# A change to a kernel

A Trainium2 kernel in Tile for eight cores. Each change is traced through the code before it is run; then its result is given, and at the end why.

## The inputs

From the reference program:

~~~python
D_MODEL = 1024
BATCH = 1
SEQ = 256
DEPTH = 2
GRID_W = 64
CTX_LEN = 256
MIX_WIDTH = 2 * D_MODEL
SSD_WIDTH = D_MODEL
SSD_HEAD_DIM = 64
SSD_HEADS = SSD_WIDTH // SSD_HEAD_DIM
SSD_GROUPS = 2
SSD_HPG = SSD_HEADS // SSD_GROUPS
SSD_STATE = 128
SSD_CHUNK = 128
CONV_K = 3
CONV_CH = SSD_WIDTH + 2 * SSD_GROUPS * SSD_STATE
GLA_HEADS = 4
GLA_V_WIDTH = MIX_WIDTH - SSD_WIDTH
GLA_K_WIDTH = GLA_V_WIDTH // 2
GLA_DK = GLA_K_WIDTH // GLA_HEADS
GLA_DV = GLA_V_WIDTH // GLA_HEADS
GLA_GATE_RANK = 16
GLA_GATE_NORM = 16.0
GLA_CHUNK = 64
D_FF = 4 * D_MODEL
EPS = 1e-6
IN_COLS = (2 * SSD_WIDTH + 2 * SSD_GROUPS * SSD_STATE + 2 * SSD_HEADS
           + 2 * GLA_K_WIDTH + 2 * GLA_V_WIDTH + 2 * GLA_GATE_RANK)
kernel_name = 'hybrid_ssd_gla_prefix_dit_block'
_drawn_inputs = setup_float32
def setup_float32(seed: int = 0) -> dict:
    key = jax.random.key(0)
    ks = jax.random.split(key, 24)
    D = D_MODEL
    f32 = jnp.float32
    def nrm(k, shape, scale):
        return jax.random.normal(k, shape, f32) * scale
    dt0 = jnp.exp(jax.random.uniform(ks[10], (DEPTH, 2, SSD_HEADS), f32)
                  * (math.log(0.1) - math.log(0.001)) + math.log(0.001))
    return {
        'x': nrm(ks[0], (BATCH, SEQ, D), 1.0),
        'c': nrm(ks[1], (BATCH, D), 1.0),
        'ctx': nrm(ks[2], (BATCH, CTX_LEN, D), 1.0),
        'c_ctx': nrm(ks[3], (D,), 1.0),
        'w_ada': nrm(ks[4], (DEPTH, D, 6 * D), 0.5 * D ** -0.5),
        'b_ada': nrm(ks[5], (DEPTH, 6 * D), 0.02),
        'norm1_g': 1.0 + nrm(ks[6], (DEPTH, D), 0.02),
        'w_in': nrm(ks[7], (DEPTH, D, IN_COLS), D ** -0.5),
        'conv_w': nrm(ks[8], (DEPTH, CONV_K, CONV_K, CONV_CH), 1.0 / CONV_K),
        'conv_b': nrm(ks[9], (DEPTH, CONV_CH), 0.02),
        'dt_bias': dt0 + jnp.log(-jnp.expm1(-dt0)),
        'a_log': jnp.log(jax.random.uniform(ks[11], (DEPTH, 2, SSD_HEADS), f32, minval=1.0, maxval=16.0)),
        'd_skip': 1.0 + nrm(ks[12], (DEPTH, 2, SSD_HEADS), 0.02),
        'ssd_norm_g': 1.0 + nrm(ks[13], (DEPTH, SSD_WIDTH), 0.02),
        'gla_w2': nrm(ks[14], (DEPTH, 2, GLA_GATE_RANK, GLA_K_WIDTH), GLA_GATE_RANK ** -0.5),
        'gla_b2': nrm(ks[15], (DEPTH, 2, GLA_K_WIDTH), 0.02),
        'gla_norm_g': 1.0 + nrm(ks[16], (DEPTH, GLA_DV), 0.02),
        'w_out': nrm(ks[17], (DEPTH, MIX_WIDTH, D), MIX_WIDTH ** -0.5),
        'norm2_g': 1.0 + nrm(ks[18], (DEPTH, D), 0.02),
        'w_ff1': nrm(ks[19], (DEPTH, D, D_FF), D ** -0.5),
        'w_ff2': nrm(ks[20], (DEPTH, D_FF, D), D_FF ** -0.5),
        'final_norm_g': 1.0 + nrm(ks[21], (D,), 0.02),
    }
def setup_float32(seed=0):
    import zlib
    import numpy as np
    out = dict(_drawn_inputs(seed))
    spreads = {}
    factors = {'norm1_g': 4.978,
     'conv_b': 26.261,
     'd_skip': 200.0,
     'ssd_norm_g': 52.018,
     'gla_b2': 8.0,
     'gla_norm_g': 26.95,
     'norm2_g': 12.348,
     'final_norm_g': 20.732}
    for name, (base, spread) in spreads.items():
        noise = np.random.default_rng([zlib.crc32(name.encode()), seed]).standard_normal(out[name].shape)
        drawn = base * np.exp(spread * noise) if base else spread * noise
        out[name] = __import__('jax').numpy.asarray(drawn.astype(out[name].dtype))
    for name, factor in factors.items():
        out[name] = (out[name] * factor).astype(out[name].dtype)
    return out
def setup_inputs():
    return {k: jnp.asarray(v).astype(jnp.bfloat16) for k, v in setup_float32(0).items()}
~~~

## The kernel

This version passes the check below. Parts that the changes do not touch are left out, as marked.

~~~python
import numpy as np
import ml_dtypes
from concourse import mybir
import concourse.bass as bass
BF = mybir.dt.bfloat16
F32 = mybir.dt.float32
U8 = mybir.dt.uint8
AF = mybir.ActivationFunctionType
OP = mybir.AluOpType
AX = mybir.AxisListType
G8 = [list(range(8))]
EPS = 1e-6
# ... lines 13 to 30 left out
def _consts():
    rm = np.ones((128, 256), np.float32)
    rm[:, ::64] = 0.0
    p = np.arange(128)
    im = (p[:, None] % 64 == np.arange(64)[None, :]).astype(np.float32)
    ident = np.eye(128, dtype=np.float32)
    ones = np.ones((128, 128), np.float32)
    ms = np.zeros((128, 2, 64), np.float32)
    j = p[:, None] % 64
# ... lines 40 to 53 stand in the diff
    s[axis] = n
    return a.broadcast_to(s)
def kernel(tc, ins, outs):
    nc = tc.nc
    V, S_, P_, T_ = nc.vector, nc.scalar, nc.gpsimd, nc.tensor
    out = outs[0]
    NOSYNC = mybir.DependencyInfo(mybir.DependencyClass.NoSync, mybir.DependencyReason.DATA)
    def after(a, b, why):
        tc.add_manual_dep(a.ins, b.ins.name, NOSYNC, reason=why)
    last_mm = {}
    def mm(t, o, lhsT, rhs, start, stop):
        i = T_.matmul(o, lhsT, rhs, start=start, stop=stop, skip_group_check=True)
        if id(t) in last_mm:
# ... lines 67 to 73 stand in the diff
            tc.psum_pool(name="ps", bufs=1) as pp:
        def PT(shape, dt, name):
            return per.tile(shape, dt, name=name, tag=name)
        cur = {"s": 0}
        OWN = ("raw", "xbc", "actC", "zr", "ug", "pay", "rec", "Hb", "Sb")
        def WT(shape, dt, name):
            nb = int(np.prod(shape[1:])) * (4 if dt == F32 else 2)
            if name.startswith(OWN):
                return wk.tile(shape, dt, name=name, tag=name, bufs=1)
            if nb <= 512:
                return wk.tile(shape, dt, name=name, tag=name, bufs=2)
            tag, b = ("k1", 7) if nb <= 1024 else ("k2", 4) if nb <= 2048 else ("k4", 2)
            tag += str(cur["s"])
            return wk.tile(shape, dt, name=name, tag=tag, bufs=b)
        def PS(name, dt=F32, small=False, shape=(128, 512)):
            tag, b = ("psm", 1) if small else ("ps0", 3) if cur["s"] == 0 else ("ps1", 4)
            return pp.tile(list(shape), dt, name=name, tag=tag, bufs=b)
        pid = nc.sync.partition_id()
        SYNC = mybir.DependencyInfo(mybir.DependencyClass.Sync, mybir.DependencyReason.DATA)
        def hold(i, prev):
            tc.add_manual_dep(i.ins, prev.ins.name, SYNC, reason="paced load")
# ... lines 95 to 102 stand in the diff
        nc.sync.dma_start(out=csr[:, 1:2], in_=ins["c_ctx"][:].unsqueeze(1), allow_slow_non_contiguous=True)
# ... lines 104 to 120 stand in the diff
        def load_ada(l, part):
            lo, hi, tg = (0, 2048, "wadaA") if part == 0 else (2048, 6144, "wadaB")
            wada[l, part] = PT([128, hi - lo], BF, tg)
            for c0 in range(lo, hi, 2048):
                i = nc.sync.dma_start(out=wada[l, part][:, c0 - lo:c0 - lo + 2048], in_=ins["w_ada"][l, :, c0:c0 + 2048])
                lastload.append(i)
        pid = nc.sync.partition_id()
        load_ada(0, 0)
        P_.dma_start(out=rows1[0:96, :], in_=ins["b_ada"][:, :].rearrange("l (k p) -> (l k) p", p=128))
        P_.dma_start(out=rows1[96:112, :], in_=ins["norm1_g"][:, :].rearrange("l (k p) -> (l k) p", p=128))
        P_.dma_start(out=rows1[112:128, :], in_=ins["norm2_g"][:, :].rearrange("l (k p) -> (l k) p", p=128))
        nc.sync.dma_start(out=rows3[0:18, :], in_=ins["conv_w"][:, :, :, bass.ds(pid * 128, 128)].rearrange("l a b n -> (l a b) n"))
        offg = (pid // 4) * 128
        nc.sync.dma_start(out=rows3[18:54, :],
                          in_=ins["conv_w"][:, :, :, 1024:1536].rearrange("l a b (t n) -> t (l a b) n", t=2)[:, :, bass.ds(offg, 128)])
        nc.sync.dma_start(out=rows2[12:14, :], in_=ins["conv_b"][:, bass.ds(pid * 128, 128)])
# ... lines 137 to 162 stand in the diff
                if n == "dt":
                    for d in range(2):
                        j = nc.sync.dma_start(out=wdt[l][:, :, d, :], in_=src[:, :, bass.ds(pid * 2 + 2560 + 16 * d, 2)],
# ... lines 166 to 173 stand in the diff
                else:
                    if n in ("B", "C"):
                        off = (pid // 4) * 128 + SEC[n]
                    elif n in ("q", "k"):
                        off = (pid // 2) * 128 + SEC[n]
                    else:
                        off = pid * 128 + SEC[n]
                    j = nc.sync.dma_start(out=win[l][IDX[n]][:], in_=src[:, :, bass.ds(off, 128)])
                if held:
                    hold(j, held)
# ... lines 184 to 209 left out
        def allgather(dst, src, pat, stream, sizes=None):
            with tc.collective(replica_groups=G8, shared_outs=[dst[:]], sems=1, stream=stream) as cc:
                (rs,) = cc.sems
                inc = cc.remote_dma_broadcast_einops(dst[:], src[:], remote_sem=rs, repeat=pat, sizes=sizes)
                cc.wait_inc(rs, inc, acquire=[dst[:]])
        def alltoall(pairs, stream):
            with tc.collective(replica_groups=G8, shared_outs=[d[:] for d, _ in pairs], sems=1, stream=stream) as cc:
                (rs,) = cc.sems
                inc = 0
                for d, sr in pairs:
                    inc += cc.remote_dma_broadcast_einops(d[:], sr[:], remote_sem=rs, rearrange="R p S f -> S p R f")
                cc.wait_inc(rs, inc, acquire=[d[:] for d, _ in pairs])
        def transp(rows, n, name, dt=F32):
            ps = PS("psT", BF, shape=(128, 128))
            T_.transpose(ps[:, 0:n], rows[0:n, :], ident[0:n, 0:n])
            t = PT([128, n], dt, name)
            V.tensor_copy(out=t[:], in_=ps[:, 0:n])
            return t
        epsd = PT([128, 1], F32, "epsd")
# ... lines 229 to 237 stand in the diff
        def TA(out, in_, func, **kw):
            kind = KIND[func]
            if tab["kind"] != kind:
                ld = S_.preload_act_table_set(SETN[kind])
                for f in tab["ops"]:
                    after(ld, f, "act table phase")
                if tab["load"] is not None:
                    after(ld, tab["load"], "act table phase")
                tab.update(kind=kind, load=ld, ops=[])
            i = S_.activation(out=out, in_=in_, func=func, **kw)
            after(i, tab["load"], "act table phase")
            tab["ops"].append(i)
            return i
        cs = PT([128, 2], BF, "cs")
        TA(out=cs[:], in_=csr[:], func=AF.Silu)
        xsq = WT([64, 1024], BF, "xsq")
        xss = PT([64, 1], F32, "xss")
        V.scalar_tensor_tensor(out=xsq[:], in0=xt[:], scalar=1.0, in1=xt[:], op0=OP.mult, op1=OP.mult, accum_out=xss[:])
        xln = PT([64, 1], F32, "xln")
        TA(out=xln[:], in_=xss[:], func=AF.Ln, scale=1.0 / 1024, bias=epsd[0:64, :])
        xrs = PT([64, 1], F32, "xrs")
        TA(out=xrs[:], in_=xln[:], func=AF.Exp, scale=-0.5)
        xh = WT([64, 1024], BF, "xh")
        V.tensor_scalar(out=xh[:], in0=xt[:], scalar1=xrs[:], scalar2=None, op0=OP.mult)
        psh = PS("psh", BF, shape=(128, 8, 64))
        for k in range(8):
            T_.transpose(psh[:, k, :], xh[:, k * 128:(k + 1) * 128], ident[0:64, 0:64])
        ugn, us = [], []
        for s in range(2):
            u = WT([128, 8 * 32], BF, "nu")
            iu = V.tensor_copy(out=u[:].rearrange("p (k t) -> p k t", k=8), in_=psh[:, :, 32 * s:32 * s + 32])
            us.append((u, iu))
        def ug_gather(s):
            ug = WT([128, 8, 256], BF, "ug%d" % s)
# ... lines 272 to 280 stand in the diff
        for k in range(8):
            T_.transpose(psx[:, k, :], xt[:, k * 128:(k + 1) * 128], ident[0:64, 0:64])
        mod = [PT([128, 6, 8, 2], F32, f"mod{l}") for l in range(2)]
        def ada(l, part, key, mid=None):
            n = 16 if part == 0 else 32
            ps = PS("psada", small=True)
            for t in range(n):
                mm(ps, ps[:, 2 * t:2 * t + 2], wada[l, part][:, t * 128:(t + 1) * 128], cs[:], True, True)
# ... lines 289 to 294 left out
            c0, c1 = (0, 2) if part == 0 else (2, 6)
# ... lines 296 to 312 left out
        for s in range(2):
            for k in range(8):
                sc, sh_ = gsc[0, 0][:, k, 1 - s:2 - s], mod[0][:, 0, k, 1 - s:2 - s]
                if k % 8 in (1, 4, 6):
                    S_.activation(out=ugn[s][:, k, :], in_=ugn[s][:, k, :], func=AF.Identity, scale=sc, bias=sh_)
                else:
                    V.tensor_scalar(out=ugn[s][:, k, :], in0=ugn[s][:, k, :], scalar1=sc, scalar2=sh_, op0=OP.mult, op1=OP.add)
        p3 = transp(rows3, 54, "p3")
        p2 = transp(rows2, 22, "p2")
# ... lines 322 to 345 stand in the diff
            S_.activation(out=sq[:], in_=h[:], func=AF.Square)
            ps = PS("psn", small=True)
            for k in range(8):
                mm(ps, ps[:, 0:32], ones, sq[:, k, :], k == 0, k == 7)
            ln = WT([128, 32], F32, "nln")
            TA(out=ln[:], in_=ps[:, 0:32], func=AF.Ln, scale=1.0 / 1024, bias=epsd[:])
            rs = WT([128, 32], F32, "nrs")
            TA(out=rs[:], in_=ln[:], func=AF.Exp, scale=-0.5)
            return rs
        def norm_mod(s, l, which, key):
# ... lines 356 to 365 left out
            ug = WT([128, 8, 256], BF, "ug%d" % s)
            allgather(ug, u, "R p (k t) -> S p k (R t)", s, dict(k=8))
            return ug
        def kview(ug, k):
            return ug[:, k, :]
        TAPS = {0: [4, 3, 5], 1: [4, 0, 1, 2, 3, 5, 6, 7, 8]}
        def proj(l, ug, name, ps, off):
            o = ps[:, off:off + 256]
            for k in range(8):
                mm(ps, o, win[l][IDX[name]][:, k, :], kview(ug, k), k == 0, k == 7)
        def phaseA(l, s, ug, full):
            cur["s"] = s
# ... lines 378 to 385 stand in the diff
                i = nc.any.tensor_copy(out=raw[:, t, :], in_=ps[:, 0:256])
                if t == 0:
                    r["first"] = i
            for t, n in enumerate(names):
                ps = PS("pscv")
# ... lines 391 to 395 left out
                for i, tap in enumerate(taps):
                    dr, dc = tap // 3 - 1, tap % 3 - 1
                    r0, r1 = max(0, -dr), nr - max(0, dr)
                    c0, c1 = max(0, -dc), ncol - max(0, dc)
# ... lines 400 to 412 stand in the diff
                proj(l, ug, "z", ps, 0)
                proj(l, ug, "r", ps, 256)
                (TA(out=zr[:].rearrange("p a t -> p (a t)"), in_=ps[:], func=AF.Silu))
                r["zr"] = zr
# ... lines 417 to 434 stand in the diff
                mm(psg, og_, wga[l][:, k, :], kview(ug, k), k == 0, k == 7)
            gab = WT([32, 256], BF, "gab")
            nc.any.tensor_copy(out=gab[:], in_=psg[0:32, 0:256])
            psl = PS("psla")
            for d in range(2):
# ... lines 440 to 460 stand in the diff
                proj(l, ug, "q", psk, 256)
            kq = WT([128, 512], BF, "kq")
            if full:
                nc.any.tensor_copy(out=kq[:], in_=psk[:])
            else:
                nc.any.tensor_copy(out=kq[:, 0:256], in_=psk[:, 0:256])
            kb = kq[:, 0:256]
            psv = PS("psv")
            for m in range(2):
# ... lines 470 to 530 stand in the diff
                    last = s == 0 and i == 3
                    Hn = WT([128, 128], F32, "H%d%d" % (d, last))
                    if H is None:
                        V.tensor_copy(out=Hn[:], in_=pss[:, c * 128:(c + 1) * 128])
# ... lines 535 to 541 stand in the diff
                    H = Hn
                    if i + 1 < 4:
                        entry[d][cs_[d][i + 1]] = Hb
                    if last:
                        fin[d] = (Hn, Hb)
            bl = WT([128, 2, 4], F32, "bl")
            bcu4 = bcu[:].rearrange("p d (c i) -> p d c i", i=64)
# ... lines 549 to 551 left out
            TA(out=gdec[:], in_=bl[:], func=AF.Exp, scale=-1.0 / 16)
            dd = WT([128, 2, 256], F32, "gdd")
            P_.tensor_tensor(out=dd[:].rearrange("p d (c i) -> p (d c) i", i=64),
                             in0=bc(bl[:].rearrange("p d c -> p (d c)"), 2, 64),
                             in1=bcu[:].rearrange("p d (c i) -> p (d c) i", i=64), op=OP.subtract)
            ee = WT([128, 2, 256], BF, "gee")
            TA(out=ee[:], in_=dd[:], func=AF.Exp, scale=-1.0 / 16)
            ke = WT([128, 2, 256], BF, "gke")
            V.tensor_tensor(out=ke[:], in0=bc(kb, 1, 2), in1=ee[:], op=OP.mult)
            pskt = PS("pskt", BF)
            for d in range(2):
                for m in range(2):
                    T_.transpose(pskt[:, (d * 2 + m) * 128:(d * 2 + m + 1) * 128], ke[:, d, m * 128:(m + 1) * 128], ident)
            keT = WT([128, 2, 2, 128], BF, "keT")
            nc.any.tensor_copy(out=keT[:].rearrange("p d m n -> p (d m n)"), in_=pskt[:])
            gentry = {0: {}, 1: {}}
# ... lines 568 to 575 stand in the diff
                    last = s == 0 and i == 3
                    Hn = WT([128, 128], F32, "S%d%d" % (d, last))
                    if H is None:
                        V.tensor_copy(out=Hn[:], in_=psu[:, c * 128:(c + 1) * 128])
                    else:
                        V.scalar_tensor_tensor(out=Hn[:], in0=H[:], scalar=gdec[:, d, c:c + 1],
                                               in1=psu[:, c * 128:(c + 1) * 128], op0=OP.mult, op1=OP.add)
                    Hb = WT([128, 128], BF, "Sb%d%d%d" % (d, i, s))
                    P_.tensor_copy(out=Hb[:], in_=Hn[:])
                    H = Hn
                    if i + 1 < 4:
                        gentry[d][cs_[d][i + 1]] = Hb
                    if last:
                        gfin[d] = (Hn, Hb)
# ... lines 590 to 642 stand in the diff
            V.tensor_tensor(out=yz[:], in0=psy[:, 0:256], in1=zr[:, 0, :], op=OP.mult)
            sq = WT([128, 2, 256], BF, "sqh")
            S_.activation(out=sq[:, 0, :], in_=yz[:], func=AF.Square)
            S_.activation(out=pay[:, :, 0:32], in_=yz[:].rearrange("p (r t) -> p r t", r=8), func=AF.Identity,
                          scale=p2[:, 8 + l:9 + l])
            eb = WT([128, 2, 256], BF, "geb")
            TA(out=eb[:], in_=bcu[:], func=AF.Exp, scale=-1.0 / 16, bias=lnq[:])
            ei = WT([128, 2, 256], BF, "gei")
            TA(out=ei[:], in_=bcu[:], func=AF.Exp, scale=1.0 / 16)
            qd = WT([128, 2, 256], BF, "gqd")
            V.tensor_tensor(out=qd[:], in0=bc(kq[:, 256:512], 1, 2), in1=eb[:], op=OP.mult)
            ki = WT([128, 2, 256], BF, "gki")
            V.tensor_tensor(out=ki[:], in0=bc(kb, 1, 2), in1=ei[:], op=OP.mult)
            psat = PS("psat")
            for d in range(2):
                for m in range(2):
                    sl = slice(m * 128, (m + 1) * 128)
# ... lines 660 to 714 left out
        def ffn(l, s, u2, mid=None):
# ... lines 716 to 731 left out
            for c2 in range(4):
                ps = PS("psf2")
                for ci in range(2):
                    ct = 2 * c2 + ci
                    for k in range(4):
                        mm(ps, ps[:, ci * 256:(ci + 1) * 256], wf2[l][:, k, ct * 128:(ct + 1) * 128], hid[:, k, :], k == 0, k == 3)
                nc.any.tensor_copy(out=sv[:, 2 * c2:2 * c2 + 2, :, :], in_=ps[:].rearrange("p (c r t) -> p c r t", c=2, r=8))
            rcv = WT([128, 8, 256], BF, "frcv")
            alltoall([(rcv, snd)], s)
            ps = PS("psrs")
            for r in range(8):
                mm(ps, ps[:, 0:256], ident, rcv[:, r, :], r == 0, r == 7)
            resid(l, s, ps, 5)
# ... lines 745 to 755 stand in the diff
        outproj(0, 0, r0["rec"])
        u2c = norm_mod(0, 0, 1, "f")
        r1 = phaseB(0, 1, ug[1], A0[1], G0[1], True, r0["fin"])
# ... lines 759 to 761 left out
        load_win(1, ("xs", "B", "C", "k", "ga", "dt", "z", "r", "q", "v"))
# ... lines 763 to 785 left out
        V.tensor_tensor(out=hg[:], in0=hres[1][:], in1=bc(p2[:, 0:8], 2, 32), op=OP.mult)
        fo = PT([128, 8 * 32], BF, "fo")
        V.tensor_tensor(out=fo[:].rearrange("p (k t) -> p k t", k=8), in0=hg[:], in1=bc(rs[:], 1, 8), op=OP.mult)
# ... lines 789 to 798 left out
~~~

## The check

Each version is built for the chip and then run in the instruction-level simulator with its race detector on. The run must end, and the outputs must be finite and agree with the reference within bounds. A version can fail by a data race, a semaphore race, a deadlock, NaN or inf, wrong values, a read of memory that it has not written, or a refusal by the build. The simulator fills memory that was never written with NaN and refuses most reads of bytes that still belong to an earlier tile. Tile gives a tile its slot at its first write; tiles of one tag take their slots in the order in which the code first writes them, while other ready work may be reordered; a deadlock over slots is found when the kernel is built.

## Change 1, to the kernel above

~~~diff
--- before.py
+++ after.py
@@ -40,14 +40,18 @@
     i = np.arange(64)[None, :]
     ms[:, 0] = i >= j
     ms[:, 1] = i <= j
-    cb = np.concatenate([ident, ones, ms.reshape(128, 128), rm, im], axis=1).astype(ml_dtypes.bfloat16)
+    ca = np.concatenate([ident, ones], axis=1).astype(ml_dtypes.bfloat16)
+    kc, kj = p[:, None] // 64, p[:, None] % 64
+    mc, mi = p[None, :] // 64, p[None, :] % 64
+    sq = [(kc == mc) & (kj <= mi), (kc == mc) & (kj >= mi), kc == mc, (kc == 0) & (mc >= 0), (kc == 1) & (mc >= 0)]
+    cb = np.concatenate([ms.reshape(128, 128), rm, im] + [q.astype(np.float32) for q in sq], axis=1).astype(ml_dtypes.bfloat16)
     mg = np.zeros((128, 2, 128), np.uint8)
     ii = np.arange(128)[None, :]
     jj = p[:, None]
     same = (ii // 64) == (jj // 64)
     mg[:, 0] = same & (ii >= jj)
     mg[:, 1] = same & (ii <= jj)
-    return cb, mg.reshape(128, 256)
+    return ca, cb, mg.reshape(128, 256)
 def bc(ap, axis, n):
     a = ap.unsqueeze(axis)
     s = list(a.shape)
@@ -67,7 +71,8 @@
             after(i, last_mm[id(t)][0], "bank order")
         last_mm[id(t)] = (i, t)
         return i
-    cb, mg = _consts()
+    ca, cb, mg = _consts()
+    d_ca = nc.inline_tensor(ca, name="own_ca")
     d_cb = nc.inline_tensor(cb, name="own_cb")
     d_mg = nc.inline_tensor(mg, name="own_mg")
     with tc.sbuf_pool(name="per", bufs=1) as per, tc.sbuf_pool(name="wk", bufs=2) as wk, \
@@ -95,8 +100,9 @@
         rows1 = PT([128, 128], BF, "rows1")
         rows2 = PT([32, 128], BF, "rows2")
         rows3 = PT([64, 128], BF, "rows3")
-        cB = PT([128, 704], BF, "cB")
-        sel = PT([128, 2, 128], F32, "sel")
+        cA = PT([128, 256], BF, "cA")
+        cB = PT([128, 1088], BF, "cB")
+        sqf = PT([128, 5, 128], F32, "sqf")
         cM = PT([128, 256], U8, "cM")
         csr = PT([128, 2], BF, "csr")
         nc.sync.dma_start(out=csr[:, 0:1], in_=ins["c"][:, :].rearrange("o p -> p o"), allow_slow_non_contiguous=True)
@@ -104,17 +110,17 @@
         xt = PT([64, 1024], BF, "xt")
         S_.dma_start(out=xt[0:32, :], in_=ins["ctx"][0, :, :])
         S_.dma_start(out=xt[32:64, :], in_=ins["x"][0, :, :])
-        S_.dma_start(out=cB[:], in_=d_cb[:, :])
+        S_.dma_start(out=cA[:], in_=d_ca[:, :])
         for dst, src in ((rows2[0:8, :], ins["final_norm_g"][:].rearrange("(k p) -> k p", p=128)),
                          (rows2[8:10, :], ins["ssd_norm_g"][:, :]),
                          (rows2[10:12, :], ins["gla_norm_g"][:, :]),
                          (rows2[18:22, :], ins["gla_b2"][:, :, :].rearrange("l d n -> (l d) n"))):
             P_.dma_start(out=dst, in_=src)
-        ident = cB[:, 0:128]
-        ones = cB[:, 128:256]
-        msk = cB[:, 256:384].rearrange("p (d i) -> p d i", d=2)
-        rm = cB[:, 384:640]
-        im = cB[:, 640:704]
+        ident = cA[:, 0:128]
+        ones = cA[:, 128:256]
+        msk = cB[:, 0:128].rearrange("p (d i) -> p d i", d=2)
+        rm = cB[:, 128:384]
+        im = cB[:, 384:448]
         mgl = cM[:].rearrange("p (d i) -> p d i", d=2)
         wada = {}
         lastload = []
@@ -137,26 +143,29 @@
         nc.sync.dma_start(out=rows2[14:18, :],
                           in_=ins["conv_b"][:, 1024:1536].rearrange("l (t n) -> t l n", t=2)[:, :, bass.ds(offg, 128)])
         def small_loads():
-            for i, nm in enumerate(("dt_bias", "a_log", "d_skip")):
-                for h in range(2):
-                    nc.sync.dma_start(out=pb[64 * h:64 * h + 64, i, :, :],
-                                      in_=ins[nm][:, :, h].unsqueeze(0).broadcast_to([64, 2, 2]),
-                                      allow_slow_non_contiguous=True)
+            nc.sync.dma_start(out=cB[:], in_=d_cb[:, :])
+            for i, nm in enumerate(("dt_bias", "a_log")):
+                nc.sync.dma_start(out=pbr[:, i, :],
+                                  in_=ins[nm][:, :, :].rearrange("l d h -> (l d h)").unsqueeze(0).broadcast_to([128, 8]))
+            for h in range(2):
+                nc.sync.dma_start(out=pb[64 * h:64 * h + 64, :, :],
+                                  in_=ins["d_skip"][:, :, h].unsqueeze(0).broadcast_to([64, 2, 2]),
+                                  allow_slow_non_contiguous=True)
             for d in range(2):
                 nc.sync.dma_start(out=w2p[16 * d:16 * d + 16, :, d, :],
                                   in_=ins["gla_w2"][:, d, :, :].rearrange("l r n -> r l n"))
             nc.sync.dma_start(out=cM[:], in_=d_mg[:, :])
-        pb = PT([128, 3, 2, 2], BF, "pb")
+        pb = PT([128, 2, 2], BF, "pb")
+        pbr = PT([128, 2, 8], BF, "pbr")
         w2p = PT([32, 2, 2, 128], BF, "w2p")
         V.memset(w2p[:], 0.0)
         SEC = {"z": 0, "xs": 1024, "B": 2048, "C": 2304, "q": 2592, "k": 3104, "v": 3616, "r": 4640}
         IDX = {n: i for i, n in enumerate(("xs", "B", "C", "z", "r", "k", "q", "v"))}
-        win, wdt, wga, wdx = [], [], [], []
+        win, wdt, wga = [], [], []
         def win_alloc(l):
             win.append([PT([128, 8, 128], BF, f"win{n}") for n in IDX])
             wdt.append(PT([128, 8, 2, 2], BF, "wdt"))
             wga.append(PT([128, 8, 32], BF, "wga"))
-            wdx.append(PT([128, 8, 2, 128], BF, "wdx"))
         def load_win(l, names, held=None):
             src = ins["w_in"][l, :, :].rearrange("(k p) n -> p k n", p=128)
             for n in names:
@@ -166,8 +175,6 @@
                                               allow_slow_non_contiguous=True)
                         if held:
                             hold(j, held)
-                    P_.tensor_copy(out=wdx[l][:].rearrange("p k d (h i) -> p (k d h) i", h=2),
-                                   in_=bc(wdt[l][:].rearrange("p k d h -> p (k d h)"), 2, 64))
                     continue
                 if n == "ga":
                     j = nc.sync.dma_start(out=wga[l][:], in_=src[:, :, 5664:5696])
@@ -229,9 +236,6 @@
         V.memset(epsd[:], EPS)
         lnq = PT([128, 1], F32, "lnq")
         V.memset(lnq[:], float(np.log(128.0 ** -0.5)))
-        V.memset(sel[:], 0.0)
-        for h in range(2):
-            V.memset(sel[64 * h:64 * h + 1, h, :], 1.0)
         SETN = {"silu": "silu_and_others", "sp": "softplus", "le": "natural_log_exp_and_others"}
         KIND = {AF.Silu: "silu", AF.Softplus: "sp", AF.Exp: "le", AF.Ln: "le"}
         tab = {"kind": None, "load": None, "ops": []}
@@ -272,9 +276,9 @@
             allgather(ug, us[s][0], "R p (k t) -> S p k (R t)", s, dict(k=8))
             ugn.append(ug)
         iu = us[0][1]
-        load_win(0, ("B", "C"), iu)
+        load_win(0, ("B", "C", "z", "r", "dt", "ga"), iu)
         small_loads()
-        load_win(0, ("k", "ga", "dt", "z", "r", "q", "v"), iu)
+        load_win(0, ("k", "q", "v"), iu)
         load_ada(0, 1)
         hres = [PT([128, 8, 32], F32, f"h{s}") for s in range(2)]
         psx = PS("psx", BF, shape=(128, 8, 64))
@@ -322,24 +326,23 @@
         for s in range(2):
             V.tensor_copy(out=hres[s][:], in_=psx[:, :, 32 * s:32 * s + 32])
         diag, dskd = {}, {}
-        pbf = PT([128, 3, 2, 2], F32, "pbf")
-        V.tensor_copy(out=pbf[:], in_=pb[:])
         def mk_diag(l, eng):
             diag[l] = PT([128, 3, 9, 128], BF, "diag")
-            dskd[l] = PT([128, 2, 128], BF, "dskd")
-            for t in range(3):
-                for tap in (4, 3, 5, 0, 1, 2, 6, 7, 8):
+            for tap in (4, 3, 5, 0, 1, 2, 6, 7, 8):
+                for t in range(3):
                     c0 = t * 18 + l * 9 + tap
-                    eng.tensor_scalar(out=diag[l][:, t, tap, :], in0=ident, scalar1=p3[:, c0:c0 + 1], scalar2=None, op0=OP.mult)
-            for d in range(2):
-                eng.tensor_scalar(out=dskd[l][:, d, :], in0=ident, scalar1=pbf[:, 2, l, d:d + 1], scalar2=None, op0=OP.mult)
-        mk_diag(0, V)
+                    if eng is None and tap in (3, 4, 5):
+                        S_.activation(out=diag[l][:, t, tap, :], in_=ident, func=AF.Identity, scale=p3[:, c0:c0 + 1])
+                    else:
+                        (eng or V).tensor_scalar(out=diag[l][:, t, tap, :], in0=ident, scalar1=p3[:, c0:c0 + 1], scalar2=None, op0=OP.mult)
+        def mk_dskd(l):
+            dskd[l] = PT([128, 128], BF, "dskd%d" % l)
+            V.tensor_scalar(out=dskd[l][:], in0=ident, scalar1=dsum[:, l:l + 1], scalar2=None, op0=OP.mult)
+        mk_diag(0, None)
         nb2 = PT([128, 4], F32, "nb2")
         V.tensor_scalar(out=nb2[:], in0=p2[:, 18:22], scalar1=-1.0, scalar2=None, op0=OP.mult)
-        xbds = [PT([128, 4, 128], BF, f"xbd{s}") for s in range(2)]
-        vbds = [PT([128, 2, 2, 128], BF, f"vbd{s}") for s in range(2)]
         attms = [PT([128, 2, 2, 128], BF, f"attm{s}") for s in range(2)]
-        for t in xbds + vbds + attms:
+        for t in attms:
             P_.memset(t[:], 0.0)
         def rms_rs(h):
             sq = WT([128, 8, 32], BF, "nsq")
@@ -378,8 +381,7 @@
             r = {}
             names = ("xs", "B", "C") if full else ("xs", "B")
             raw = WT([128, 3, 256], BF, "raw%d" % s)
-            act = WT([128, 2, 4, 2, 64], BF, "xbc%d" % s)
-            actC = WT([128, 256], BF, "actC%d" % s)
+            act = WT([128, 3, 256], BF, "xbc%d" % s)
             for t, n in enumerate(names):
                 ps = PS("psraw")
                 proj(l, ug, n, ps, 0)
@@ -400,13 +402,8 @@
                     mm(ps, ov[:, r0:r1, c0:c1], diag[l][:, t, tap, :],
                        iv[:, r0 + dr:r1 + dr, c0 + dc:c1 + dc], i == 0, i == len(taps) - 1)
                 bcol = p2[:, 12 + 2 * t + l:13 + 2 * t + l]
-                if t < 2:
-                    (TA(out=act[:, t, :, :, :], in_=bc(ps[:, 0:256].rearrange("p (c i) -> p c i", c=4), 2, 2),
-                                               func=AF.Silu, bias=bcol))
-                else:
-                    (TA(out=actC[:], in_=ps[:, 0:256], func=AF.Silu, bias=bcol))
+                TA(out=act[:, t, :], in_=ps[:, 0:256], func=AF.Silu, bias=bcol)
             r["act"] = act
-            r["actC"] = actC
             if full:
                 zr = WT([128, 2, 256], BF, "zr%d" % s)
                 ps = PS("pszr")
@@ -417,18 +414,20 @@
             return r
         def phaseG(l, s, ug):
             cur["s"] = s
-            psd = PS("psdt")
-            for d in range(2):
-                o = psd[:, d * 256:(d + 1) * 256]
+            psd = PS("psdt", small=True)
+            for m in range(2):
                 for k in range(8):
-                    mm(psd, o, wdx[l][:, k, d, :], kview(ug, k), k == 0, k == 7)
-            cd = WT([128, 2, 2, 256], F32, "cd")
-            for d in range(2):
-                (TA(out=cd[:, 0, d, :], in_=psd[:, d * 256:(d + 1) * 256], func=AF.Softplus,
-                                         bias=pbf[:, 0, l, d:d + 1]))
-            V.tensor_tensor_scan(out=cd[:, 1, 0, :], data0=rm, data1=cd[:, 0, 0, :], initial=0.0, op0=OP.mult, op1=OP.add)
-            V.tensor_tensor_scan(out=cd[:, 1, 1, ::-1], data0=rm, data1=cd[:, 0, 1, ::-1], initial=0.0, op0=OP.mult, op1=OP.add)
-            cum = cd[:, 1, :, :]
+                    mm(psd, psd[:, m * 4:m * 4 + 4], ug[:, k, m * 128:(m + 1) * 128],
+                       wdt[l][:, k, :, :].rearrange("p d h -> p (d h)"), m == 0 and k == 0, m == 1 and k == 7)
+            dtr = WT([128, 2, 2, 2], F32, "dtr")
+            V.tensor_tensor(out=dtr[:], in0=psd[:, 0:8].rearrange("p (m d h) -> p d m h", m=2, d=2),
+                            in1=bc(pbr[:, 0, 4 * l:4 * l + 4].rearrange("p (d h) -> p d h", d=2), 2, 2), op=OP.add)
+            dt = WT([128, 2, 2, 2], F32, "dt")
+            TA(out=dt[:], in_=dtr[:], func=AF.Softplus)
+            adt = WT([128, 2, 2, 2], F32, "adt")
+            V.tensor_tensor(out=adt[:], in0=dt[:], in1=bc(aneg[:, 4 * l:4 * l + 4].rearrange("p (d h) -> p d h", d=2), 2, 2), op=OP.mult)
+            mdt = WT([128, 2, 4, 64], BF, "mdt")
+            P_.tensor_tensor(out=mdt[:], in0=bc(msk, 2, 4), in1=bc(dt[:].rearrange("p d m h -> p d (m h)"), 3, 64), op=OP.mult)
             psg = PS("psga")
             og_ = psg[0:32, 0:256]
             for k in range(8):
@@ -440,21 +439,33 @@
                 mm(psl, psl[:, d * 256:(d + 1) * 256], w2p[:, l, d, :], gab[:], True, True)
             la = WT([128, 2, 256], F32, "la")
             for d in range(2):
-                (TA(out=la[:, d, :], in_=psl[:, d * 256:(d + 1) * 256], func=AF.Softplus, scale=-1.0,
-                                         bias=nb2[:, 2 * l + d:2 * l + d + 1]))
+                TA(out=la[:, d, :], in_=psl[:, d * 256:(d + 1) * 256], func=AF.Softplus, scale=-1.0,
+                   bias=nb2[:, 2 * l + d:2 * l + d + 1])
             bcu = WT([128, 2, 256], F32, "bcu")
             V.tensor_tensor_scan(out=bcu[:, 0, :], data0=rm, data1=la[:, 0, :], initial=0.0, op0=OP.mult, op1=OP.add)
             V.tensor_tensor_scan(out=bcu[:, 1, ::-1], data0=rm, data1=la[:, 1, ::-1], initial=0.0, op0=OP.mult, op1=OP.add)
-            return cd, bcu
+            return dt, adt, mdt, bcu
         def phaseB(l, s, ug, A_, G_, full, init):
             cur["s"] = s
-            cd, bcu = G_
-            cum = cd[:, 1, :, :]
+            dt, adt, mdt, bcu = G_
             res = {}
             act = A_["act"]
-            xsT = act[:, 0, :, 0, :]
-            CT = A_["actC"][:]
-            dup = lambda t, c: act[:, t, c, :, :].rearrange("p a i -> p (a i)")
+            xsT, BT, CT = act[:, 0, :], act[:, 1, :], act[:, 2, :]
+            fl = lambda t: t[:].rearrange("p d m h -> p (d m h)")
+            psc = PS("psc", small=True)
+            for d in range(2):
+                mm(psc, psc[:, 4 * d:4 * d + 4], sqf[:, d, :], fl(adt)[:, 4 * d:4 * d + 4], d == 0, False)
+            for i in range(3):
+                mm(psc, psc[:, 8 + 8 * i:16 + 8 * i], sqf[:, 2 + i, :], fl(adt), False, i == 2)
+            cc = WT([128, 32], F32, "cc")
+            V.tensor_copy(out=cc[:], in_=psc[:, 0:32])
+            dec = WT([128, 2, 2, 2, 2], F32, "dec")
+            TA(out=dec[:].rearrange("p c d m h -> p (c d m h)"), in_=cc[:, 16:32], func=AF.Exp)
+            dif = WT([128, 8], F32, "dif")
+            V.tensor_tensor(out=dif[:], in0=cc[:, 8:16], in1=cc[:, 0:8], op=OP.subtract)
+            wst = WT([128, 8], F32, "wst")
+            TA(out=wst[:], in_=dif[:], func=AF.Exp)
+            V.tensor_tensor(out=wst[:], in0=wst[:], in1=fl(dt), op=OP.mult)
             psk = PS("pskq")
             proj(l, ug, "k", psk, 0)
             if full:
@@ -470,61 +481,31 @@
                 for k in range(8):
                     mm(psv, psv[:, m * 128:(m + 1) * 128], ug[:, k, m * 128:(m + 1) * 128],
                        win[l][IDX["v"]][:, k, :], k == 0, k == 7)
-            vv = psv[:, 0:256].rearrange("p (m n) -> p m n", m=2)
-            vbd = vbds[s]
-            for h in range(2):
-                nc.any.tensor_copy(out=vbd[64 * h:64 * h + 64, :, h, :], in_=vv[64 * h:64 * h + 64, :, :])
-            if full:
-                vp = WT([128, 2, 128], BF, "vp")
-                nc.any.tensor_copy(out=vp[:], in_=vv)
-            pr = WT([128, 16, 64], F32, "cpr")
-            V.tensor_tensor(out=pr[:], in0=cd[:].rearrange("p a d (c i) -> p (a d c) i", i=64), in1=bc(im, 1, 16), op=OP.mult)
-            col = WT([128, 16], F32, "col")
-            V.tensor_reduce(out=col[:], in_=pr[:], axis=AX.X, op=OP.add)
-            dtc = col[:, 0:8].rearrange("p (d c) -> p d c", d=2)
-            cuc = col[:, 8:16].rearrange("p (d c) -> p d c", d=2)
-            tot = WT([128, 2, 4], F32, "tot")
-            cum4 = cum.rearrange("p d (c i) -> p d c i", i=64)
-            V.tensor_copy(out=tot[:, 0, :], in_=cum4[:, 0, :, 63])
-            V.tensor_copy(out=tot[:, 1, :], in_=cum4[:, 1, :, 0])
-            dif = WT([128, 2, 4], F32, "dif")
-            V.tensor_tensor(out=dif[:], in0=tot[:], in1=cuc, op=OP.subtract)
-            at = WT([128, 2, 4], F32, "at")
-            V.tensor_tensor(out=at[:], in0=tot[:], in1=bc(aneg[:, l, :], 2, 4), op=OP.mult)
-            adif = WT([128, 2, 4], F32, "adif")
-            V.tensor_tensor(out=adif[:], in0=dif[:], in1=bc(aneg[:, l, :], 2, 4), op=OP.mult)
-            TA(out=adif[:], in_=adif[:], func=AF.Exp)
-            wcol = WT([128, 2, 4], F32, "wcol")
-            V.tensor_tensor(out=wcol[:], in0=adif[:], in1=dtc, op=OP.mult)
-            psde = PS("psdec", small=True)
-            for h in range(2):
-                mm(psde, psde[:, 8 * h:8 * h + 8], sel[:, h, :], at[:].rearrange("p d c -> p (d c)"), True, True)
-            dec = WT([128, 2, 2, 4], F32, "dec")
-            TA(out=dec[:].rearrange("p h d c -> p (h d c)"), in_=psde[:, 0:16], func=AF.Exp)
-            psxd = PS("psxd")
-            psbd = PS("psbd")
-            for c in range(4):
-                mm(psxd, psxd[:, c * 128:(c + 1) * 128], dup(0, c), ident, True, True)
-            for c in range(4):
-                mm(psbd, psbd[:, c * 128:(c + 1) * 128], dup(1, c), ident, True, True)
-            xbd = xbds[s]
-            xdv = psxd[:].rearrange("p (c n) -> p c n", c=4)
-            for h in range(2):
-                nc.any.tensor_copy(out=xbd[64 * h:64 * h + 64, :, 64 * h:64 * h + 64],
-                                   in_=xdv[64 * h:64 * h + 64, :, 64 * h:64 * h + 64])
-            bd = WT([128, 4, 128], BF, "bd")
-            nc.any.tensor_copy(out=bd[:].rearrange("p c n -> p (c n)"), in_=psbd[:])
-            xw = WT([128, 4, 2, 128], BF, "xw")
-            for d in range(2):
-                V.tensor_tensor(out=xw[:, :, d, :], in0=xbd[:], in1=bc(wcol[:, d, :], 2, 128), op=OP.mult)
+            vp = WT([128, 2, 128], BF, "vp")
+            nc.any.tensor_copy(out=vp[:], in_=psv[:, 0:256].rearrange("p (m n) -> p m n", m=2))
+            psx = PS("psxb", BF)
+            for t in range(2):
+                for m in range(2):
+                    T_.transpose(psx[:, (2 * t + m) * 128:(2 * t + m + 1) * 128], act[:, t, m * 128:(m + 1) * 128], ident)
+            xb = WT([128, 2, 2, 128], BF, "xb")
+            nc.any.tensor_copy(out=xb[:].rearrange("p a m n -> p (a m n)"), in_=psx[:])
+            xw = WT([128, 2, 4, 64], BF, "xw")
+            V.tensor_tensor(out=xw[:], in0=bc(xb[:, 0, :, :].rearrange("p m (h q) -> p (m h) q", h=2), 1, 2),
+                            in1=bc(wst[:].rearrange("p (d a) -> p d a", d=2), 3, 64), op=OP.mult)
             cs_ = {0: [0, 1, 2, 3], 1: [3, 2, 1, 0]}
             nst = 4 if s == 0 else 3
             entry = {0: {}, 1: {}}
             fin = {}
             for d in range(2):
                 pss = PS("psst")
-                for c in cs_[d][:nst]:
-                    mm(pss, pss[:, c * 128:(c + 1) * 128], bd[:, c, :], xw[:, c, d, :], True, True)
+                for c2 in range(2):
+                    for m in range(2):
+                        c = 2 * m + c2
+                        if c not in cs_[d][:nst]:
+                            continue
+                        sl = slice(64 * c2, 64 * c2 + 64)
+                        mm(pss, pss[:, c * 128:(c + 1) * 128], xb[sl, 1, m, :],
+                           xw[sl, d, 2 * m:2 * m + 2, :].rearrange("p h q -> p (h q)"), True, True)
                 H = init[0][d][0] if init else None
                 entry[d][cs_[d][0]] = init[0][d][1] if init else None
                 for i, c in enumerate(cs_[d][:nst]):
@@ -535,7 +516,8 @@
                     else:
                         for h in range(2):
                             V.scalar_tensor_tensor(out=Hn[:, 64 * h:64 * h + 64], in0=H[:, 64 * h:64 * h + 64],
-                                                   scalar=dec[:, h, d, c:c + 1], in1=pss[:, c * 128 + 64 * h:c * 128 + 64 * h + 64],
+                                                   scalar=dec[:, c % 2, d, c // 2, h:h + 1],
+                                                   in1=pss[:, c * 128 + 64 * h:c * 128 + 64 * h + 64],
                                                    op0=OP.mult, op1=OP.add)
                     Hb = WT([128, 128], BF, "Hb%d%d%d" % (d, i, s))
                     P_.tensor_copy(out=Hb[:], in_=Hn[:])
@@ -568,8 +550,11 @@
             gfin = {}
             for d in range(2):
                 psu = PS("psu")
-                for m in range(2):
-                    mm(psu, psu[:, m * 256:(m + 1) * 256], keT[:, d, m, :], vbd[:, m, :, :].rearrange("p h n -> p (h n)"), True, True)
+                for c2 in range(2):
+                    for m in range(2):
+                        c = 2 * m + c2
+                        sl = slice(64 * c2, 64 * c2 + 64)
+                        mm(psu, psu[:, c * 128:(c + 1) * 128], keT[sl, d, m, :], vp[sl, m, :], True, True)
                 H = init[1][d][0] if init else None
                 gentry[d][cs_[d][0]] = init[1][d][1] if init else None
                 for i, c in enumerate(cs_[d][:nst]):
@@ -590,53 +575,65 @@
             res["fin"] = (fin, gfin)
             if not full:
                 return res
-            D = WT([128, 2, 4, 64], F32, "D")
-            for d in range(2):
-                for c in range(4):
-                    V.tensor_scalar(out=D[:, d, c, :], in0=cum4[:, d, c, :], scalar1=cuc[:, d, c:c + 1], scalar2=0.0,
-                                    op0=OP.subtract, op1=OP.max)
-            E = WT([128, 2, 4, 64], BF, "E")
-            for d in range(2):
-                TA(out=E[:, d, :, :], in_=D[:, d, :, :], func=AF.Exp, scale=aneg[:, l, d:d + 1])
-            F = WT([128, 2, 256], BF, "F")
-            for d in range(2):
-                TA(out=F[:, d, :], in_=cum[:, d, :], func=AF.Exp, scale=aneg[:, l, d:d + 1])
+            R = WT([128, 8, 64], F32, "R")
+            P_.tensor_tensor(out=R[:], in0=bc(im, 1, 8), in1=bc(cc[:, 0:8], 2, 64), op=OP.mult)
+            psD = PS("psD")
+            mm(psD, psD[:], sqf[:, 2, :], R[:].rearrange("p a i -> p (a i)"), True, True)
+            D = WT([128, 8, 64], F32, "D")
+            V.tensor_tensor(out=D[:], in0=psD[:].rearrange("p (a i) -> p a i", a=8), in1=bc(cc[:, 0:8], 2, 64), op=OP.subtract)
+            V.tensor_scalar(out=D[:], in0=D[:], scalar1=0.0, scalar2=None, op0=OP.min)
+            E = WT([128, 8, 64], BF, "E")
+            TA(out=E[:], in_=D[:], func=AF.Exp)
+            F = WT([128, 8], F32, "Fc")
+            TA(out=F[:], in_=cc[:, 0:8], func=AF.Exp)
             pscb = PS("pscb")
-            for c in range(4):
-                mm(pscb, pscb[:, c * 64:(c + 1) * 64], dup(1, c), CT[:, c * 64:(c + 1) * 64], True, True)
+            for c2 in range(2):
+                sl = slice(64 * c2, 64 * c2 + 64)
+                for m in range(2):
+                    c = 2 * m + c2
+                    mm(pscb, pscb[sl, m * 64:(m + 1) * 64], BT[:, c * 64:(c + 1) * 64], CT[:, c * 64:(c + 1) * 64], True, True)
+            cbs = WT([128, 2, 2, 64], BF, "cbs")
+            nc.any.tensor_copy(out=cbs[:], in_=bc(pscb[:, 0:128].rearrange("p (m i) -> p m i", m=2), 2, 2))
             cbm = WT([128, 2, 4, 64], BF, "cbm")
-            V.tensor_tensor(out=cbm[:], in0=bc(pscb[:, 0:256].rearrange("p (c i) -> p c i", c=4), 1, 2),
-                            in1=bc(msk, 2, 4), op=OP.mult)
-            Ed = WT([128, 8, 64], BF, "Ed")
-            V.tensor_tensor(out=Ed[:], in0=E[:].rearrange("p d c i -> p (d c) i"), in1=bc(col[:, 0:8], 2, 64), op=OP.mult)
+            V.tensor_tensor(out=cbm[:], in0=mdt[:], in1=bc(cbs[:].rearrange("p m h i -> p (m h) i"), 1, 2), op=OP.mult)
             M = WT([128, 2, 4, 64], BF, "M")
-            V.tensor_tensor(out=M[:].rearrange("p d c i -> p (d c i)"), in0=Ed[:].rearrange("p a i -> p (a i)"),
-                            in1=cbm[:].rearrange("p d c i -> p (d c i)"), op=OP.mult)
+            V.tensor_tensor(out=M[:].rearrange("p d a i -> p (d a i)"), in0=E[:].rearrange("p a i -> p (a i)"),
+                            in1=cbm[:].rearrange("p d a i -> p (d a i)"), op=OP.mult)
             psyo = PS("psyo")
-            yo = psyo[:].rearrange("p (d t) -> p d t", d=2)
-            for d in range(2):
-                for c in range(4):
-                    if entry[d].get(c) is not None:
-                        mm(psyo, yo[:, d, c * 64:(c + 1) * 64], entry[d][c][:], CT[:, c * 64:(c + 1) * 64], True, True)
-            tt = WT([128, 2, 256], BF, "yt")
+            yo = psyo[:].rearrange("p (d m n) -> p d m n", d=2, m=2)
+            for c2 in range(2):
+                sl = slice(64 * c2, 64 * c2 + 64)
+                for d in range(2):
+                    for m in range(2):
+                        c = 2 * m + c2
+                        if entry[d].get(c) is not None:
+                            mm(psyo, yo[sl, d, m, :], CT[:, c * 64:(c + 1) * 64], entry[d][c][:], True, True)
+            tt = WT([128, 2, 2, 128], BF, "yt")
+            ttv = tt[:].rearrange("p d m (h q) -> p (d m h) q", h=2)
+            yov = psyo[:].rearrange("p (a q) -> p a q", a=8)
             if init:
-                V.tensor_tensor(out=tt[:], in0=yo, in1=F[:], op=OP.mult)
-                rng = {0: (0, 256), 1: (0, 256)}
+                V.tensor_tensor(out=ttv, in0=yov, in1=bc(F[:], 2, 64), op=OP.mult)
             else:
-                rng = {0: (64, 256), 1: (0, 192)}
-                for d in range(2):
-                    a, b = rng[d]
-                    V.tensor_tensor(out=tt[:, d, a:b], in0=yo[:, d, a:b], in1=F[:, d, a:b], op=OP.mult)
+                for sl, a, b in ((slice(64, 128), 0, 6), (slice(0, 64), 2, 8)):
+                    V.tensor_tensor(out=ttv[sl, a:b], in0=yov[sl, a:b], in1=bc(F[sl, a:b], 2, 64), op=OP.mult)
             psy = PS("psy")
-            psy4 = psy[:, 0:256].rearrange("p (c i) -> p c i", c=4)
-            mm(psy, psy4, dskd[l][:, 0, :], xsT, True, False)
-            mm(psy, psy4, dskd[l][:, 1, :], xsT, False, False)
-            for d in range(2):
-                for c in range(4):
-                    mm(psy, psy[:, c * 64:(c + 1) * 64], xbd[:, c, :], M[:, d, c, :], False, False)
-            for d in range(2):
-                a, b = rng[d]
-                mm(psy, psy[:, a:b], ident, tt[:, d, a:b], False, d == 1)
+            mm(psy, psy[:, 0:256], dskd[l][:], xsT, True, False)
+            for c2 in range(2):
+                sl = slice(64 * c2, 64 * c2 + 64)
+                for h in range(2):
+                    hs = slice(64 * h, 64 * h + 64)
+                    for m in range(2):
+                        c = 2 * m + c2
+                        for d in range(2):
+                            mm(psy, psy[hs, c * 64:(c + 1) * 64], xb[sl, 0, m, hs], M[sl, d, 2 * m + h, :], False, False)
+            for c2 in range(2):
+                sl = slice(64 * c2, 64 * c2 + 64)
+                for m in range(2):
+                    c = 2 * m + c2
+                    for d in range(2):
+                        if entry[d].get(c) is not None:
+                            mm(psy, psy[:, c * 64:(c + 1) * 64], tt[sl, d, m, :], ident[sl, sl], False,
+                               c2 == 1 and m == 1 and d == 1)
             zr = A_["zr"]
             pay = WT([128, 8, 128], BF, "pay%d" % s)
             yz = WT([128, 256], BF, "yz")
@@ -745,11 +742,17 @@
         load_wout(0)
         load_rest(0)
         ug = ugn
+        anegf = PT([128, 8], F32, "anegf")
+        TA(out=anegf[:], in_=pbr[:, 1, :], func=AF.Exp)
+        aneg = PT([128, 8], F32, "aneg")
+        V.tensor_scalar(out=aneg[:], in0=anegf[:], scalar1=-1.0, scalar2=None, op0=OP.mult)
         A0 = [phaseA(0, s, ug[s], True) for s in range(2)]
         G0 = [phaseG(0, s, ug[s]) for s in range(2)]
-        aneg = PT([128, 2, 2], F32, "aneg")
-        TA(out=aneg[:], in_=pbf[:, 1, :, :], func=AF.Exp)
-        V.tensor_scalar(out=aneg[:], in0=aneg[:], scalar1=-1.0, scalar2=None, op0=OP.mult)
+        V.tensor_copy(out=sqf[:].rearrange("p a n -> p (a n)"), in_=cB[:, 448:1088])
+        dsum = PT([128, 2], F32, "dsum")
+        V.tensor_tensor(out=dsum[:], in0=pb[:, :, 0], in1=pb[:, :, 1], op=OP.add)
+        for l in range(2):
+            mk_dskd(l)
         ada(0, 1, "b")
         mkG(0, 1)
         r0 = phaseB(0, 0, ug[0], A0[0], G0[0], True, None)
~~~

### Trace

1. Hunks in order.
- `_consts`: `ca` (ident, ones) splits from `cb`, which gains five 128x128 matrices.
- `cA`, wider `cB` and `sqf` replace `sel`; `cB` now loads in `small_loads`.
- `pb` shrinks to d_skip; `pbr` holds dt_bias and a_log. `wdx`, `xbds` and `vbds` go.
- The load order changes; `mk_diag` uses ScalarE for three taps; `mk_dskd` makes one summed diagonal per layer.
- phaseA writes one `act` [128,3,256].
- phaseG computes dt token-major in `psm` and makes `mdt` in tag k1.
- phaseB: `psc` gives cumulative sums by matmul. States, GLA updates, `pscb`, `psyo` and `psy` use 64-row or 64-column matmuls.
- The tail computes `aneg` early, then `sqf` and `dsum`.

2. Constant widths. `cb` is 128+256+64+5*128 = 1088, matching `cB`. `msk` 0:128, `rm` 128:384, `im` 384:448 and `sqf` from 448:1088 (640 = 5*128) agree. `cA` is 256. The only early readers of constants take `ident`, from `cA`. Closed by `S_.dma_start(out=cA[:], in_=d_ca[:, :])`.

3. Are `pbr`, `pb` and `cB` written before use? `small_loads()` is called before the tail; `anegf` reads `pbr[:, 1, :]`, `dsum` reads `pb`, and `sqf` is copied from `cB` before phaseB. The old `[:, :, h]` for h in 0,1 without `pid` shows two heads per core, so `(l d h)` is 8. Both partition halves of `pb` are filled. Closed.

4. `psd`: m=0,k=0 starts, m=1,k=0 does not. The Trainium skill's PSUM page states that a starting matmul clears the bits of the whole bank over its quadrants, and that a later one overwrites where the bit is clear. Columns 4:8 are therefore overwritten, then accumulated. `"p (m d h) -> p d m h"` reads column 4m+2d+h, as written by `wdt` (d h). The same holds for `psc`: the d=0 matmul starts, and columns 4:8, 8:16, 16:24, 24:32 fall on clear bits. Closed.

5. Meaning of `cc`. `sqf[0]` (kj<=mi) gives the forward inclusive sum, `sqf[1]` the backward one, `sqf[2]` the half's total, `sqf[3]` and `sqf[4]` the totals of half 0 and half 1 on all partitions. `dec[:, c % 2, d, c // 2, h]` matches the (c d m h) layout. `wst` = exp(tot-cum)*dt. `psD` yields cum at i in the same half; D = cum_i - cum_j, clamped at 0. Signs agree because `aneg` is already applied. Closed.

6. Unwritten `psyo` parts when `init` is None: c=0,d=0 (half 0, a=0,1) and c=3,d=1 (half 1, a=6,7) are absent. The reads are partitions 64:128 with a 0:6, and 0:64 with a 2:8. The final matmuls skip the same two. For s=1, `init` gives each direction its first entry and three steps give the rest; `pss` c=3 for d=0 is not read. Closed.

7. Slots, tag k10 (7): `mdt`, `kq`, `xb`, `xw`, `ee`, `ke`, `keT` are seven; `E` is eighth. Must `E` wait for `mdt`, read only by `cbm` behind it? In the old code `kq`, `bd`, `ee`, `ke`, `keT`, `E`, `F` filled seven and `cbm` followed while `kq` lived until `ki`, so slots are not strictly rotated. `xw` and `ee` are free by then. At `cbm` the necessary live set is `mdt`, `kq`, `xb`, `E`, `cbm`: five. `psm` tiles are each drained by a vector copy or add. No deadlock shown.

8. Operand legality. `mdt` and `R` on GpSimd read only SBUF. `dtr`, `D` and `ttv` each have one PSUM input. The 64-partition operands start at 0 or 64, and both operands of each 64-row matmul start alike. `tt[sl,d,m,:]` (64x128) with `ident[sl,sl]` (64x64) writes 128x64, matching `psy[:, c*64:(c+1)*64]`. SBUF shrinks overall: `wdx`, `xbds`, `vbds` and `sel` exceed `sqf`, `cA` and the growth of `cB`. Closed.

9. Row tiles. The state loop for d=0, s=0:
c2=0,m=0: `xb[0:64,1,0,:]` writes `pss[:, 0:128]`;
c2=0,m=1: `xb[0:64,1,1,:]` writes `pss[:, 256:384]`;
c2=1,m=0: `xb[64:128,1,0,:]` writes `pss[:, 128:256]`;
c2=1,m=1: rows 64:128 write `pss[:, 384:512]`.
`pss` is 512 fp32, one 2 KiB bank, and every output spans all four quadrants. The second and third matmuls sit on different row tiles, 0 and 64, in one bank. What orders them?

10. The printed ordering is `after(i, last_mm[id(t)][0], "bank order")`, a NoSync edge: issue order only, no semaphore. The Trainium skill's TensorE page says that tiles in different row groups run concurrently, a few nanoseconds apart, so issue order does not keep their writes apart. Its PSUM page says that different row tiles may not access one bank at the same time, that software must synchronise them, and that such writes into one bank and quadrant raise the collision error. Tile supplies only queue order between two TensorE instructions, which does not suffice across row tiles of one tiling mode that write one bank and quadrant. Nothing stands between the second and third matmul on TensorE except possibly other ready work. The question stays open into a fault.

11. The old code avoided this: the block-diagonal `vbd` and `xbd`, and `dup` with its duplicated columns, kept K=128, so each matmul used the full array. The printed K=32 and K=64 matmuls and transposes kept to row 0. The removed blocks were thus what kept one row tile per bank.

12. Remaining places. `psu` repeats the pattern with `keT[sl, d, m, :]`, `vp[sl, m, :]`. In `psy`, c2=0 ends on row 0, output partitions 64:128, and c2=1 begins on row 64, partitions 0:64: different quadrants at that seam. The final loop `tt[sl, d, m, :]` goes from row 0 to row 64 with 128 output partitions and collides again. `psyo` and `pscb` have K=128 and only column tiles, with disjoint quadrants, which is permitted. The psxb transposes use all rows.

13. Values. One bf16 rounding of the summed skip is about 2^-9 relative, small beside other bf16 steps.

14. Weighing. The arithmetic, layout, written ranges and slots close. What remains is two row tiles writing one PSUM bank with issue order only, first in `psst` of phaseB(0,0), then `psu` and the end of `psy`. The doubt is whether the detector treats neighbouring TensorE writes as concurrent; the documented rule calls it a conflict. The forecast is a PSUM bank conflict.

Verdict before the run: it fails with a data race (chance of passing: 40 in 100).

### Result

The version failed with a data race.

~~~text
concourse.bass_interp.WorkerRaceCondition: Worker process crashed during simulation: 1 (exit code 1), 2 (exit code 1), 3 (exit code 1), 4 (exit code 1), 5 (exit code 1), 6 (exit code 1), 7 (exit code 1), 8 (exit code 1)
Worker 1 raised bass_rust.PsumBankConflict: PSUM bank conflict (core 0): PE WRITE(psst_700) and the earlier PE WRITE(psst_700) both use PSUM bank 0, partitions 0-31, and nothing orders them: the earlier instruction is PE instruction #573 and engine PE is only synchronized with PE instructions through #547. PSUM collision: two Tensor Engine matmuls from different row tiles (stationary operands at SBUF partitions 0 and 64, tiling mode 64x128) write the same PSUM bank quadrant (partitions 0-127 and 0-127) without ordering. The PE array runs different row tiles of one tiling mode concurrently; on  [cut]
Prior Instruction I-702 :  PE Matmult out=[dt.float32@psst_700_set+256:[[512, 128], [1, 128]]] in=[dt.bfloat16@xw_698_set+128:[[512, 64], [1, 128]], dt.bfloat16@xb_696_set+384:[[512, 64], [1, 128]]] start_tensor_calc=True stop_tensor_calc=True tile_size=(64, 128) tile_position=(0, 0) ldweights=False  layer=timed_kernel
Current Instruction I-703 :  PE Matmult out=[dt.float32@psst_700_set+128:[[512, 128], [1, 128]]] in=[dt.bfloat16@xw_698_set+32768:[[512, 64], [1, 128]], dt.bfloat16@xb_696_set+33024:[[512, 64], [1, 128]]] start_tensor_calc=True stop_tensor_calc=True tile_size=(64, 128) tile_position=(64, 0) ldweights=False  layer=timed_kernel
Prior Instruction Traceback:
File "kernel.py", line 758, in kernel
r0 = phaseB(0, 0, ug[0], A0[0], G0[0], True, None)
File "kernel.py", line 507, in phaseB
mm(pss, pss[:, c * 128:(c + 1) * 128], xb[sl, 1, m, :],
File "kernel.py", line 69, in mm
i = T_.matmul(o, lhsT, rhs, start=start, stop=stop, skip_group_chec
~~~

## Trying a fix

Steps 9 and 10 found this: I-702 and I-703, both writing psst_700, use row tiles 0 and 64. `psu` and `psy` repeat it; beyond step 12, `psy`'s 64x64 loop also revisits partitions 0-63 unordered. A repair must give each `c2` its own PSUM tile. The message is cut.

~~~diff
--- before.py
+++ after.py
@@ -498,5 +498,5 @@
             fin = {}
             for d in range(2):
-                pss = PS("psst")
+                pss = [PS("psst") for _ in range(2)]
                 for c2 in range(2):
                     for m in range(2):
@@ -505,5 +505,5 @@
                             continue
                         sl = slice(64 * c2, 64 * c2 + 64)
-                        mm(pss, pss[:, c * 128:(c + 1) * 128], xb[sl, 1, m, :],
+                        mm(pss[c2], pss[c2][:, c * 128:(c + 1) * 128], xb[sl, 1, m, :],
                            xw[sl, d, 2 * m:2 * m + 2, :].rearrange("p h q -> p (h q)"), True, True)
                 H = init[0][d][0] if init else None
@@ -513,10 +513,10 @@
                     Hn = WT([128, 128], F32, "H%d%d" % (d, last))
                     if H is None:
-                        V.tensor_copy(out=Hn[:], in_=pss[:, c * 128:(c + 1) * 128])
+                        V.tensor_copy(out=Hn[:], in_=pss[c % 2][:, c * 128:(c + 1) * 128])
                     else:
                         for h in range(2):
                             V.scalar_tensor_tensor(out=Hn[:, 64 * h:64 * h + 64], in0=H[:, 64 * h:64 * h + 64],
                                                    scalar=dec[:, c % 2, d, c // 2, h:h + 1],
-                                                   in1=pss[:, c * 128 + 64 * h:c * 128 + 64 * h + 64],
+                                                   in1=pss[c % 2][:, c * 128 + 64 * h:c * 128 + 64 * h + 64],
                                                    op0=OP.mult, op1=OP.add)
                     Hb = WT([128, 128], BF, "Hb%d%d%d" % (d, i, s))
@@ -550,10 +550,10 @@
             gfin = {}
             for d in range(2):
-                psu = PS("psu")
+                psu = [PS("psu") for _ in range(2)]
                 for c2 in range(2):
                     for m in range(2):
                         c = 2 * m + c2
                         sl = slice(64 * c2, 64 * c2 + 64)
-                        mm(psu, psu[:, c * 128:(c + 1) * 128], keT[sl, d, m, :], vp[sl, m, :], True, True)
+                        mm(psu[c2], psu[c2][:, c * 128:(c + 1) * 128], keT[sl, d, m, :], vp[sl, m, :], True, True)
                 H = init[1][d][0] if init else None
                 gentry[d][cs_[d][0]] = init[1][d][1] if init else None
@@ -562,8 +562,8 @@
                     Hn = WT([128, 128], F32, "S%d%d" % (d, last))
                     if H is None:
-                        V.tensor_copy(out=Hn[:], in_=psu[:, c * 128:(c + 1) * 128])
+                        V.tensor_copy(out=Hn[:], in_=psu[c % 2][:, c * 128:(c + 1) * 128])
                     else:
                         V.scalar_tensor_tensor(out=Hn[:], in0=H[:], scalar=gdec[:, d, c:c + 1],
-                                               in1=psu[:, c * 128:(c + 1) * 128], op0=OP.mult, op1=OP.add)
+                                               in1=psu[c % 2][:, c * 128:(c + 1) * 128], op0=OP.mult, op1=OP.add)
                     Hb = WT([128, 128], BF, "Sb%d%d%d" % (d, i, s))
                     P_.tensor_copy(out=Hb[:], in_=Hn[:])
@@ -617,7 +617,8 @@
                 for sl, a, b in ((slice(64, 128), 0, 6), (slice(0, 64), 2, 8)):
                     V.tensor_tensor(out=ttv[sl, a:b], in0=yov[sl, a:b], in1=bc(F[sl, a:b], 2, 64), op=OP.mult)
-            psy = PS("psy")
-            mm(psy, psy[:, 0:256], dskd[l][:], xsT, True, False)
+            psy = [PS("psy") for _ in range(2)]
+            half = lambda a, c2: a.rearrange("p (m c i) -> p c m i", m=2, c=2)[:, c2, :, :]
             for c2 in range(2):
+                mm(psy[c2], half(psy[c2][:, 0:256], c2), dskd[l][:], half(xsT, c2), True, False)
                 sl = slice(64 * c2, 64 * c2 + 64)
                 for h in range(2):
@@ -626,17 +627,16 @@
                         c = 2 * m + c2
                         for d in range(2):
-                            mm(psy, psy[hs, c * 64:(c + 1) * 64], xb[sl, 0, m, hs], M[sl, d, 2 * m + h, :], False, False)
+                            mm(psy[c2], psy[c2][hs, c * 64:(c + 1) * 64], xb[sl, 0, m, hs], M[sl, d, 2 * m + h, :], False, False)
             for c2 in range(2):
                 sl = slice(64 * c2, 64 * c2 + 64)
-                for m in range(2):
+                es = [(m, d) for m in range(2) for d in range(2) if entry[d].get(2 * m + c2) is not None]
+                for m, d in es:
                     c = 2 * m + c2
-                    for d in range(2):
-                        if entry[d].get(c) is not None:
-                            mm(psy, psy[:, c * 64:(c + 1) * 64], tt[sl, d, m, :], ident[sl, sl], False,
-                               c2 == 1 and m == 1 and d == 1)
+                    mm(psy[c2], psy[c2][:, c * 64:(c + 1) * 64], tt[sl, d, m, :], ident[sl, sl], False, (m, d) == es[-1])
             zr = A_["zr"]
             pay = WT([128, 8, 128], BF, "pay%d" % s)
             yz = WT([128, 256], BF, "yz")
-            V.tensor_tensor(out=yz[:], in0=psy[:, 0:256], in1=zr[:, 0, :], op=OP.mult)
+            for c2 in range(2):
+                V.tensor_tensor(out=half(yz[:], c2), in0=half(psy[c2][:, 0:256], c2), in1=half(zr[:, 0, :], c2), op=OP.mult)
             sq = WT([128, 2, 256], BF, "sqh")
             S_.activation(out=sq[:, 0, :], in_=yz[:], func=AF.Square)
~~~

Each bank now receives one 64-row tile per half; `psy` also gets a full-array skip product first, in another tiling mode. Two tiles live at once fit `ps0`'s three and `ps1`'s four slots, since vector reads free both before they are needed again. Remaining risks are the mode change inside `psy`, a left-out use of `psy`, and value or slot faults that the early stop hid. The patch closes every printed cross-row write, so passing is somewhat likelier than not. Chance of passing: 70 in 100.

The patched version passed the check.

The run confirms that with `psst`, `psu` and `psy` split by `c2` no check fires; it does not prove a hunk alone, nor the moved stop flag (patched version not run on a chip). The patch cures the fault and keeps the 64-row matmuls, giving up one shared bank per product, the single skip matmul and the single `yz` multiply. "must give each `c2` its own PSUM tile" is too strong: a wait between the row tiles would also order the writes.

## Why change 1 failed

The deciding rule is on the PSUM page of the Trainium skill and in the message: matmuls of different row tiles of one tiling mode must not write one bank quadrant unordered, and different columns do not help.

Before the change, `bd`, `xw`, `xbd` and `vbd` covered all 128 partitions, so these matmuls had no second row tile.

A chip would be harmed: the same page reports error 1004 from four fp32 columns upward, and these writes have 128 (this kernel not run on a chip).

The trace in hindsight. Steps 9 and 10 decided it.

Step 7 is false in "psm tiles are each drained by a vector copy or add": `psn` is also `small=True` and is read by `TA(... func=AF.Ln ...)`. Its finding of no slot deadlock held: the failing version was built and reached the simulator, and the patched version passed.

Step 12 compares only neighbours in `psy`. The `h` 0 matmuls of `c2` 0 and of `c2` 1 write the same partitions from rows 0 and 64, with four `h` 1 matmuls between and no wait; the `h` 1 matmuls of the two halves do the same. That is a likely further conflict, which no run tested alone. The patched version has neither this nor the `psu` and final `psy` faults of step 12.

The result settles step 14's doubt about the detector: it does treat such TensorE writes as a conflict.

To carry over. When full-height matmuls are split into row tiles, here 64-row halves at partitions 0 and 64, check that different row tiles of one tiling mode never write one PSUM bank quadrant without a wait or an explicit drain. Compare every such pair in the bank, not only neighbours, and count a `NoSync` edge as issue order only.
